# A change to a kernel

A Trainium2 kernel in raw Bass. Each change is traced through the code before it is run; then its result is given, and at the end why.

## The inputs

From the reference program:

~~~python
D_MODEL = 1024
BATCH = 1
SEQ = 512
DEPTH = 1
N_META = 16
CONV_WIDTH = D_MODEL
CONV_KERNEL = 31
RWKV_HEAD = 64
RWKV_HEADS = D_MODEL // RWKV_HEAD
RWKV_WIDTH = RWKV_HEADS * RWKV_HEAD
DECAY_LORA = 64
ICLR_LORA = 64
GATE_LORA = 160
D_FF = 2816
FFN_KERNEL = 3
ALPHA = (2.0 * DEPTH) ** 0.25
BETA = (8.0 * DEPTH) ** -0.25
LN_EPS = 1e-5
GN_EPS = 64e-5
N_RWKV_COLS = 3 * RWKV_WIDTH + DECAY_LORA + ICLR_LORA + GATE_LORA
N_IN = 2 * CONV_WIDTH + N_RWKV_COLS + 2 * D_MODEL
_first_inputs = first_inputs
_narrow_inputs = first_inputs
DEPTH_2 = 2
GRID_W = 64
CTX_LEN = 256
BRANCH_W = 512
NA_HEADS = 8
NA_DH = BRANCH_W // NA_HEADS
NA_WIN_R = 8
NA_WIN_C = 16
DA_HEADS = 4
DA_DH = 64
DA_VD = 2 * DA_DH
DA_QK = DA_HEADS * 2 * DA_DH
GM_GROUPS = 4
GM_CHUNK = 128
GM_GW = BRANCH_W // GM_GROUPS
N_BRANCH = 3
N_EXPERTS = 16
EC_CAPACITY = 2
EXPERT_FF = 1024
Q_BLOCK = 128
ROPE_THETA = 10000.0
ROPE_AXIS = DA_DH // 2
N_MOD = 6
EPS = 1e-6
KV_COLS = sum(KV_SIZES)
def setup_inputs(seed=0):
    out = dict(first_inputs(seed))
    for name, value in second_inputs(seed + 1).items():
        if name != "x":
            out[name + "_2"] = value
    return out
def setup_inputs(seed=0):
    import zlib
    import numpy as np
    out = dict(_drawn_inputs(seed))
    spreads = {}
    factors = {'ctx_2': 4.238,
     'b_ada_2': 6.24,
     'g_norm1_2': 8.0,
     'g_norm2_2': 8.0,
     'na_rpb_2': 8.0,
     'da_lam_q1_2': 8.0,
     'da_lam_k1_2': 8.0,
     'da_lam_q2_2': 8.0,
     'da_lam_k2_2': 39.652,
     'da_subln_g_2': 8.0,
     'gm_ln_g_2': 8.0,
     'gm_ln_b_2': 8.0,
     'gm_b_s_2': 8.0}
    for name, (base, spread) in spreads.items():
        noise = np.random.default_rng([zlib.crc32(name.encode()), seed]).standard_normal(out[name].shape)
        drawn = base * np.exp(spread * noise) if base else spread * noise
        out[name] = jnp.asarray(drawn.astype(out[name].dtype))
    for name, factor in factors.items():
        out[name] = (out[name] * factor).astype(out[name].dtype)
    return out
~~~

## The kernel

This version passes the check below. Parts that the changes do not touch are left out, as marked.

~~~python
from contextlib import ExitStack
import numpy as np
import concourse.bass as bass
from concourse import mybir
F32 = mybir.dt.float32
U32 = mybir.dt.uint32
ALU = mybir.AluOpType
ACT = mybir.ActivationFunctionType
AX = mybir.AxisListType
ds = bass.ds
P = 128
D = 1024
KT = D // P
N_META = 16
SEQ = 512
T1 = N_META + SEQ
C1 = T1 // 2
CONV_K = 31
HEADS = 16
HD = 64
# ... lines 21 to 23 left out
CH = 64
PADT = CH - N_META
TP = T1 + PADT
NCH = TP // CH
LEVELS = 6
ALPHA = 2.0 ** 0.25
LN_EPS, GN_EPS, RMS_EPS = 1e-5, 64e-5, 1e-6
# ... lines 31 to 40 left out
    def done(self, n=None):
        self.eng.wait_ge(self.sem, self.n if n is None else n)
# ... lines 43 to 62 left out
GRID_W, WIN_R, WIN_C = 64, 8, 16
ROWS2 = SEQ // GRID_W
P_COLS, NEAR = P // ROWS2, 32
N_BAND = (P_COLS + NEAR - 1) * ROWS2
BW = 512
NA_H, DA_H = 8, 4
N_EXP, EXP_FF = 16, 1024
CAP, CAPC = 2 * SEQ // N_EXP, 2 * CTX // N_EXP
# ... lines 71 to 74 left out
def constants_two():
    i = np.arange(P)
    rot = np.zeros((P, P))
    first = i[i % 32 < 16]
# ... lines 79 to 83 left out
    for block, start in zip((0, 1, edge), starts):
        column = block * P_COLS + i[:, None] // ROWS2
        first = np.clip(column - WIN_C // 2, 0, GRID_W - WIN_C)
# ... lines 87 to 100 left out
class Dense:
    def __init__(self, slabs, tps, kt, chunks, dmas=1, cols=None):
        self.slabs, self.tps, self.kt, self.chunks, self.dmas = slabs, tps, kt, chunks, dmas
        self.cols = cols or tps * P
class Seven(Dense):
    pass
# ... lines 107 to 116 left out
    tile, slot, used, last, step = 0, 0, [0, 0], [0, 0], 0
    for s in stages.values():
        s.tile0, s.slot0, s.used0, s.last0 = tile, slot, list(used), list(last)
        s.pairs = []
# ... lines 121 to 147 left out
        s.tile1 = tile
def build(nc, I, out):
    ctx = ExitStack()
    sems = {}
    def S(name):
        if name not in sems:
            sems[name] = nc.alloc_semaphore(name)
        return sems[name]
    A = ctx.enter_context(nc.sbuf_tensor("arena", [P, 53200], F32))
    PS = ctx.enter_context(nc.psum_tensor("psum", [P, 8, BANK], F32))
    def sb(off, n, p0=0, p1=P):
        return A[p0:p1, off:off + n]
    PAR = 0
# ... lines 161 to 165 left out
    H = RING + 2 * SLOT
    HP = T1 + 1
    CS = H + KT * HP
    R_, K_, V_ = CS + KT * T1, CS + KT * T1 + KT * TP, CS + KT * T1 + 2 * KT * TP
    A_, B_ = V_ + KT * TP, V_ + 2 * KT * TP
    LO = B_ + KT * TP
    PL = LO + 1600
    BNS = LO + 1680
    TMP = BNS + KT * T1
# ... lines 175 to 206 left out
    assert rows <= 712
# ... lines 208 to 210 left out
    X2 = CS
    HB = X2 + KT * T2
    YA, YB, YC = (HB + KT * T2 + n * 4 * T2 for n in range(3))
    QR, KR, VR = (HB + KT * T2 + (3 + n) * 4 * T2 for n in range(3))
# ... lines 215 to 217 left out
    ROT, O128, WIN = 1280, 1408, 1536
    CNT, TOK = WIN + 3 * NEAR, WIN + 3 * NEAR + 4
    PICK = TOK + SEQ
    N_CONST2 = PICK + N_EXP - ROT
# ... lines 222 to 227 stand in the diff
                nc.dram_tensor("moe_c", (CTX, D), F32, kind="Internal").ap()]
    two, shifted = [(0, C1), (C1, C1)], [(-1, C1 + 1), (C1 - 1, C1 + 1)]
    st = {
# ... lines 231 to 237 stand in the diff
    apart = [(0, CTX), (CTX, SEQ)]
    for l in range(DEPTH2):
        q = everything if l < DEPTH2 - 1 else xs_only
        nt = T2 // P if l < DEPTH2 - 1 else SEQ // P
        st[f"u{l}"] = Dense(1, 4, KT, q)
        st[f"v{l}"] = Dense(1, nt, KT, [(0, BW)], cols=BW)
        st[f"ka{l}"] = Dense(1, 4, KT, apart)
        st[f"va{l}"] = Dense(1, T2 // P, KT, [(0, BW)], cols=BW)
        st[f"qa{l}"] = Dense(1, 4, KT, apart if l < DEPTH2 - 1 else xs_only)
        st[f"kb{l}"] = Dense(1, 4, KT, everything)
        st[f"vb{l}"] = Dense(1, T2 // P, KT, [(0, BW)], cols=BW)
        st[f"qb{l}"] = Dense(1, 4, KT, q)
        for b in range(3):
            st[f"merge{b}{l}"] = Merge(KT, BW // P)
        st[f"out{l}"] = Seven(2, 4, KT, q)
    plan(st)
    FULL0, FREE0 = 16, 2
# ... lines 255 to 258 left out
    def stream(sp, name, src, pre=(), beside=None):
        s = st[name]
        for sem, v in pre:
            sp.wait_ge(sem, v)
        def one(n, u):
            q = (s.slot0 + u) % 2
            if isinstance(n, int) and n < 2:
                if s.last0[q]:
                    sp.wait_ge(S("acc_full"), FULL0 + s.last0[q])
            else:
                sp.wait_ge(S("acc_full"), (n - 1) * s.tps + (FULL0 + s.tile0))
            for dst, ap in src(n, slot[q]):
                sp.dma_start(dst, ap).then_inc(S(f"w_in{q}"), 16)
            if beside:
                beside(n)
        loop(sp, s.slabs, one, straight=beside is not None)
    def loop(eng, n, one, straight=False):
# ... lines 276 to 278 left out
        pairs = (n - head) // 2
# ... lines 280 to 285 left out
    def products(pe, name, rhs, pre=(), width=None, depth=None, beside=None, first=None):
        s = st[name]
        for sem, v in pre:
            pe.wait_ge(sem, v)
        def one(n, u):
            q = (s.slot0 + u) % 2
            w = w_slab(s)(q)
            pe.wait_ge(S(f"w_in{q}"), (n - u) * (8 * s.dmas) + 16 * (s.used0[q] + s.dmas))
            for j in range(s.tps):
                region = (s.tile0 + u * s.tps + j) % 2
                m = width[j] if width else P
                pe.wait_ge(S("acc_free"), n * s.tps + (s.tile0 + j + 1 + (FREE0 - 2)))
                for c, (c0, cn) in enumerate(s.chunks):
                    for k in range(s.kt):
                        kp = depth[k] if depth else P
                        if first and isinstance(n, int) and n == 0 and j == 0 and c == 0:
                            pe.wait_ge(*first(k))
                        mm = pe.matmul(PS[0:m, 2 * region + c, 0:cn], w[0:kp, k, j * P:j * P + m], rhs(k, c0, cn),
                                       start=(k == 0), stop=(k == s.kt - 1))
                mm.then_inc(S("acc_full"), 1)
                if beside:
                    beside(n * s.tps + j)
        loop(pe, s.slabs, one, straight=beside is not None)
    def take(act, name, evac, pre=(), width=None, free=None, after=None, beside=None):
        s = st[name]
        for sem, v in pre:
            act.wait_ge(sem, v)
        def one(n, u):
            if free:
                free(n)
            for j in range(s.tps):
                region = (s.tile0 + u * s.tps + j) % 2
                m = width[j] if width else P
                act.wait_ge(S("acc_full"), n * s.tps + (s.tile0 + j + 1 + FULL0))
                acc = PS[0:m, 2 * region:2 * region + len(s.chunks), 0:max(cn for _, cn in s.chunks)]
                evac(n * s.tps + j, acc, u * s.tps + j).then_inc(S("acc_free"), 1)
                if beside:
                    beside(n * s.tps + j)
            if after:
                after(n, u)
        loop(act, s.slabs, one, straight=beside is not None)
    M1, M2, M6, M5, M7, M3 = range(1, 7)
# ... lines 328 to 342 left out
    def seven_first_sums(eng, tt, p, sums):
        block = seven_landed(eng, p)
        s1, s2 = sums(p)
        tt(s1, block(1, 0), block(1, 1), ALU.add).then_inc(S("sv_sum"), 1)
        eng.wait_ge(S("sv_sum"), 4 * p.g + S1)
        tt(s2, s1, block(0, 0), ALU.subtract).then_inc(S("sv_sum"), 1)
        tt(block(1, 0), block(0, 0), block(1, 0), ALU.subtract).then_inc(S("sv_sum"), 1)
    def seven_last_sum(eng, tt, p, sums):
        a12 = seven_landed(eng, p)(0, 1)
# ... lines 352 to 371 stand in the diff
        block = seven_landed(pe, p, second=False)
        s1, s2 = sums(p)
        ready = t0 if callable(t0) else lambda i: (S("sv_t"), t0 + i)
        def product(bank, w, v, fresh, k0=None):
            for k in range(h):
                if k0 is not None and first:
                    pe.wait_ge(*first(k0 + k))
                tile = v[k] if isinstance(v, list) else v[:, k, :]
                mm = pe.matmul(PS[:, bank, 0:cn], w[:, k, :], tile, start=fresh and k == 0, stop=k == h - 1,
                               skip_group_check=not fresh)
            return mm
        pe.wait_ge(S("acc_free"), free - 1)
        product(a, block(0, 0), x(0, 0), True, 0).then_inc(S("sv_pe"), 1)
        product(b, block(0, 1), x(1, 0), True, h).then_inc(S("sv_pe"), 1)
        if between:
            between()
        pe.wait_ge(S("sv_sum"), 4 * p.g + S2)
        pe.wait_ge(S("sv_cp"), 3 * p.g + P_DONE)
        pe.wait_ge(*ready(2))
        product(a, s2, t(2), False).then_inc(S("sv_pe"), 1)
        pe.wait_ge(S("acc_free"), free)
        product(c, s1, t(1), True).then_inc(S("sv_pe"), 1)
        pe.wait_ge(S("sv_sum"), 4 * p.g + S3)
# ... lines 395 to 400 stand in the diff
        pe.wait_ge(S("acc_free"), free + 1)
        pe.wait_ge(*ready(4))
        product(a, block(1, 1), t(4), False).then_inc(S("acc_full"), 2)
    def seven_copy(act, p, made, dst, cn, free=None):
        a, b, c = seven_banks(p)
        if free:
            act.wait_ge(*free)
        act.wait_ge(S("sv_pe"), 6 * p.g + made)
        nc.scalar.activation(dst, PS[:, c if made == M5 else a, 0:cn], ACT.Copy).then_inc(S("sv_cp"), 1)
    def seven_last(eng, p):
        eng.wait_ge(S("acc_full"), FULL0 + p.tile + 2)
        eng.wait_ge(S("sv_c"), 2 * p.g + 2)
        return seven_banks(p)[0]
    def seven_c11(dve, p, m1, cn, out):
        b = seven_banks(p)[1]
        dve.wait_ge(S("sv_pe"), 6 * p.g + M2)
        dve.wait_ge(S("sv_cp"), 3 * p.g + P_DONE)
        nc.vector.tensor_tensor(out, m1, PS[:, b, 0:cn], ALU.add).then_inc(S("sv_c"), 1)
    def seven_c22(dve, p, m5, cn, out):
        a = seven_banks(p)[0]
        dve.wait_ge(S("sv_pe"), 6 * p.g + M7)
        dve.wait_ge(S("sv_cp"), 3 * p.g + V_DONE)
        nc.vector.tensor_tensor(out, m5, PS[:, a, 0:cn], ALU.add).then_inc(S("acc_free"), 1)
    def seven_c12(dve, p, u2, cn, out):
        c = seven_banks(p)[2]
        dve.wait_ge(S("sv_pe"), 6 * p.g + M3)
        nc.vector.tensor_tensor(out, u2, PS[:, c, 0:cn], ALU.add).then_inc(S("sv_c"), 1)
    def taken(name, n=None):
        s = st[name]
        return S("acc_free"), FREE0 + s.tile0 + (s.tile1 - s.tile0 if n is None else n)
    def at(off, n, p0=0, p1=P):
        return A[p0:p1, off:off + n] if isinstance(off, int) else A[p0:p1, ds(off, n)]
    def halves(ap):
        return ap.rearrange("p (c n) -> p c n", c=2)
    ln_n = {"pe": 0, "act": 0, "dve": 0}
    SQ, RSTD = TMP, TMP + 1536
    LNB = [SQ, RSTD]
    def stat(b, t):
        return PS[:, b:b + 2, 0:t // 2]
    def ln_pe(pe, x, t, pre, center=True):
        n = ln_n["pe"]
        ln_n["pe"] += 1
        for sem, v in pre:
# ... lines 444 to 457 left out
    def ln_dve(dve, step, x, xn, t, eps, center=True, pre=()):
# ... lines 459 to 470 left out
        rstd = at(LNB[1], t)
# ... lines 472 to 500 left out
    total, base = {}, {}
    LNB2 = [SCR + 4096, SCR + 4096 + 2 * T2]
    dve_steps = [0]
    def inc(ins, name, n=1, times=1):
# ... lines 505 to 528 left out
    def layer(l):
# ... lines 530 to 546 left out
        LAM, LAMS = TAIL + 160, TAIL + 416
        BAND, RPB, RPT = YB, YB + 2 * N_BAND, YB + 2 * N_BAND + P
# ... lines 549 to 561 left out
        VSH = YB + 2 * BW
# ... lines 563 to 631 left out
        slabs = [(0, 0, 0), (0, 0, 1), (0, 1, 0), (0, 1, 1)]
        for e in range(N_EXP):
            slabs += [(e + 1, 0, 0), (e + 1, 0, 1), (e, 2, 0), (e, 2, 1), (e + 1, 1, 0), (e + 1, 1, 1)]
        slabs = [x for x in slabs if x[0] < N_EXP]
# ... lines 636 to 681 left out
            sp.wait_ge(S("acc_full"), FULL0 + st[f"out{l}"].tile1)
# ... lines 683 to 718 left out
        def _(pe):
# ... lines 720 to 727 left out
                    pe.wait_ge(S("acc_free"), s.tile0 + n + 1 + FREE0 - 2)
# ... lines 729 to 775 left out
            def neighbours():
# ... lines 777 to 804 left out
                def gather(n):
# ... lines 806 to 811 left out
                    if not own:
                        first = VR + (2 + b // 3 * 2) * BW if b in (0, 3) else VSH + (b - 1) * BW
# ... lines 814 to 919 left out
            for n, p in enumerate(out7):
                if n == 0:
                    pe.wait_ge(S("merge"), merge_n(2, 2))
                    seven_products(pe, p, sums7, m7, m7_t, hn, tm0, between=shift_beside,
                                   first=lambda k: (S("merge"), merge_n(2, 2 if k < KT // 2 else 4)))
# ... lines 925 to 966 left out
            def turn_rows(src, done):
                for k in range(KT):
                    c0 = src + k // 4 * BW
# ... lines 970 to 1117 left out
        def _(act):
            def modulated(sg, sh, k, spans):
                for v, (c0, cn) in spans:
                    ins = nc.scalar.activation(at(hb(k) + c0, cn), at(hb(k) + c0, cn), ACT.Identity,
                                               bias=mod(sh, k, v), scale=at(sg + 2 * k + v, 1))
                return ins
            both = [(1, (0, CTX)), (0, (CTX, SEQ))]
            ln_act(act, xk, hb, T2, lambda k: modulated(SG1, 0, k, both), center=False,
                   pre=[(S("mod_ready"), base.get("mod_ready", 0) + 1)])
# ... lines 1127 to 1145 left out
            for a in range(2):
                for q in range(4):
                    r, first = slice(32 * q, 32 * q + 32), WIN_R - 1 - 4 * a - q
                    ins = nc.scalar.activation(A[r, RPT + a * HD:RPT + a * HD + HD].rearrange("p (h k) -> p h k", h=NA_H),
# ... lines 1150 to 1158 left out
            def neighbours():
# ... lines 1160 to 1165 left out
                def power(n):
                    own = na[n][1]
                    wt(act, "na_max", n + 1)
                    for h in range(2):
                        x = at(NA_S(n) + h * BW, CTX if own else BW)
                        inc(nc.scalar.activation(x, PS[:, 2 * (n % 2) + h, 0:CTX] if own else x, ACT.Exp,
                                                 bias=at(cell(n, 0) + h, 1), accum_out=at(cell(n, 1) + h, 1)), "na_e")
# ... lines 1173 to 1179 left out
                def take_out(n):
# ... lines 1181 to 1183 left out
                    if own:
                        ins = nc.scalar.activation(at(YA + i * T2 + b * P, P), src, ACT.Copy)
                    else:
                        ins = nc.scalar.activation(by_column(YA + i * T2 + CTX)[:, b * P_COLS:(b + 1) * P_COLS, :],
# ... lines 1188 to 1279 left out
            def scale_x(i):
                k = order7[i]
                act.wait_ge(S("acc_free"), FREE0 + out7[i // 2].tile + 2)
# ... lines 1283 to 1285 left out
                for v, (c0, cn) in spans:
                    ins = nc.scalar.activation(at(hb(k) + c0, cn), at(xk(k) + c0, cn), ACT.Copy, scale=at(SG2 + 2 * k + v, 1))
# ... lines 1288 to 1330 left out
            def take_rows(dst, turned, n, done):
                wt(act, turned, n + 1)
                for k in range(KT):
                    ins = nc.scalar.activation(at(dst + k * P, P), PS[:, 6 + k // 4, k % 4 * P:k % 4 * P + P], ACT.Identity,
                                               bias=at(SHIFT + k % 4 * 4 + k // 4 * 2 + (done == "xsc"), 1))
# ... lines 1336 to 1343 left out
            def take_hidden(e):
                b, turned = 3 * (e % 2), HID[e % 2] + HIDT
                wt(act, "hid_turned", e + 1)
                ins = nc.scalar.activation(at(turned, BW).rearrange("p (h c s) -> p c h s", h=2, s=CAP),
                                           PS[:, b, :].rearrange("p (c h s) -> p c h s", c=4, h=2), ACT.Copy)
                if not last:
                    parts = PS[0:HD, b + 2, :].rearrange("p (c h q s) -> p c h q s", c=4, h=2, q=2)
                    for q in range(2):
                        dst = at(turned + BW, CTX, q * HD, q * HD + HD).rearrange("p (h c s) -> p c h s", h=2, s=CAPC)
                        ins = nc.scalar.activation(dst, parts[:, :, :, q, :], ACT.Copy)
                inc(ins, "hid_taken")
            def take_ye(e):
# ... lines 1356 to 1363 left out
                for c in range(2):
                    r = slice(c * HD, c * HD + HD)
                    ins = nc.scalar.activation(at(ye + c * BW, BW, u * HD, u * HD + HD), PS[r, b + 1, :], ACT.Copy,
                                               scale=at(gate, 1, c * HD, c * HD + HD))
                inc(ins, "ye")
                if not last:
# ... lines 1370 to 1372 left out
                    for c in range(4):
                        r = slice(c * 32, c * 32 + 32)
                        ins = nc.scalar.activation(at(yec + c * CTX, CTX, q * 32, q * 32 + 32),
# ... lines 1376 to 1472 left out
        def _(dve):
# ... lines 1474 to 1531 left out
            ins = V.tensor_reduce(at(LAMS, 2), at(LAM, 4 * HD).rearrange("p (n m c) -> p n m c", m=2, c=HD)[:, :, 0, :],
# ... lines 1533 to 1538 left out
            for t in range(4):
                wt(dve, "bias_made", t + 1)
                made = PS[:, 4 + t, :].rearrange("p (j h k) -> p j h k", j=8, h=NA_H)
# ... lines 1542 to 1700 left out
                        V.tensor_tensor(x, PS[:, a, 0:hn], gate_at(hi % 4, 0), ALU.mult).then_inc(S("acc_free"), 1)
                        if b:
                            dve.wait_ge(S("acc_free"), FREE0 + p.tile + 2)
# ... lines 1704 to 1707 left out
            def into_x(src, tile, c, last_of=None):
                for v, c0, cn in kinds7(c):
                    x = at(xk(tile) + q0 + c * hn + c0, cn)
                    ins = V.scalar_tensor_tensor(out=x, in0=src[:, c0:c0 + cn], scalar=mod(2, tile, v), in1=x,
# ... lines 1712 to 1743 left out
            sums = PS[:, 6:8, 0:nt // 2 * 32].rearrange("p h (t e) -> p h t e", e=32)
            two = lambda ap: ap.rearrange("p (h t) e -> p h t e", h=2)
# ... lines 1746 to 1804 left out
            def hidden(e):
# ... lines 1806 to 1808 left out
                ins = V.tensor_tensor(at(hid, BW), at(hid, BW), PS[:, b + 1, :], ALU.mult)
                if not last:
                    wt(dve, "siluc", e + 1)
                    ins = V.tensor_tensor(at(hid + BW, CTX), at(hid + BW, CTX), PS[:, b + 2, CTX:2 * CTX], ALU.mult)
# ... lines 1813 to 1858 left out
    hk = lambda k: H + k * HP + 1
# ... lines 1860 to 1882 left out
    N_GATE = 2 * KT
    gate_st = [FREE + (3 + n) * T1 for n in range(4)]
    gate_w = [RING + st["lora_up"].slot0 * SLOT + (n + 1) * D for n in range(3)]
    gate_dram = nc.dram_tensor("gate_tiles", (N_GATE, P, T1), F32, kind="Internal").ap()
    CVS = BNS
    NH = KT * CH
    W_MB, W_MK, W_BT, W_KT, W_VT, W_XT = ([RING + o + u * n for u in range(2)] for o, n in (
# ... lines 1890 to 1892 left out
    GUP = [TMP + 7 * NH, LO, W_MK[(NCH - 2) % 2]]
# ... lines 1894 to 1913 left out
    UP_T, UP_S = CS, DOWN_S[1][1]
# ... lines 1915 to 1917 left out
    assert UP_C + 3 * C1 <= F_ and F_ + FT * T1 <= RAW and RAW + (FT + HALF) * P <= DOWN_W[0]
    assert UP_S + HALF * P + 2 * C1 <= DOWN_T and DOWN_T4[-1] + C1 <= 53200
    ffn7 = st["ffn_up"].pairs
# ... lines 1921 to 1927 left out
    down7 = st["ffn_down"].pairs
    for n, p in enumerate(down7):
        p.second = DOWN_W[n % 2], f"w_second{n % 2}", 16 * (n // 2 + 1)
    tiles_of = lambda off: at(off, HALF * C1).rearrange("p (k t) -> p k t", t=C1)
    down_x = lambda j, c: at(F_ + j * HALF * T1, HALF * T1).rearrange("p (k t) -> p k t", t=T1)[:, :, c * C1:c * C1 + C1]
    down_t = lambda i: (tiles_of(DOWN_T), tiles_of(DOWN_T + HALF * C1), down_x(0, 1), [at(o, C1) for o in DOWN_T4])[i - 1]
# ... lines 1934 to 1939 stand in the diff
    block.__enter__()
    @block.sync
    def _(sp):
        sp.dma_start(A[:, IDN:IDN + N_CONST], I["const1"]).then_inc(S("const_in"), 16)
# ... lines 1944 to 1955 left out
        def slabs(w, first):
            wv = w.rearrange("(k p) n -> p k n", p=P)
            def src(n, dst):
                c0 = n * (4 * P) + first
                ap = wv[:, :, c0:c0 + 4 * P] if isinstance(n, int) else wv[:, :, ds(c0, 4 * P)]
                return [(dst[:, 0:KT * 4 * P].rearrange("p (k n) -> p k n", k=KT), ap)]
            return src
# ... lines 1963 to 1979 left out
        stream(sp, "lora", lambda n, dst: [(
            dst[:, 0:KT * 384].rearrange("p (k n) -> p k n", k=KT)[:, :, 0:n_lora],
            w_in.rearrange("(k p) n -> p k n", p=P)[:, :, 5 * D:5 * D + n_lora])], beside=lora_beside)
        stream(sp, "rkv", slabs(w_in, 2 * D), beside=rkv_beside)
        stream(sp, "lora_up", lambda n, dst: [(dst[0:HD, 0:D], I["w_decay_up"][0]), (dst[HD:P, 0:D], I["a_up"][0])])
        def gate_slab(g):
            c0 = 2 * D + 3360 + g * P
            sp.dma_start(at(gate_w[g % 3], D).rearrange("p (k n) -> p k n", k=KT),
                         w_in.rearrange("(k p) n -> p k n", p=P)[:, :, c0:c0 + P]).then_inc(S(f"gate_in{g % 3}"), 16)
        for g in range(3):
            gate_slab(g)
        for g in range(N_GATE):
# ... lines 1992 to 1994 left out
            sp.wait_ge(S("gate_taken"), g + 1)
            sp.dma_start(gate_dram[g], at(gate_st[g % 4], T1)).then_inc(S(f"gate_out{g % 4}"), 16)
        sp.wait_ge(S("prep_done"), KT)
        sp.dma_start(at(GUP[0], D), I["g_up"][0][0:P, :]).then_inc(S("g_up_in"), 16)
# ... lines 1999 to 2013 stand in the diff
        up = I["ffn_up"][0].rearrange("(k p) n -> p k n", p=P)
        def ffn_src(n, dst):
            dst = dst.rearrange("p (k h n) -> p k h n", k=KT, h=2)
            cut = lambda c0: up[:, :, c0:c0 + 2 * P] if isinstance(n, int) else up[:, :, ds(c0, 2 * P)]
            return [(dst[:, :, h, :], cut(n * (2 * P) + h * D_FF)) for h in range(2)]
        sp.wait_ge(S("res1"), KT)
        sp.dma_start(at(RAW, 2 * D).rearrange("p (t c) -> p t c", t=2),
                     I["ctx_2"][0].rearrange("(t p) c -> p t c", p=P)).then_inc(S("ctx_in"), 16)
        stream(sp, "ffn_up", ffn_src)
# ... lines 2023 to 2025 left out
        for n, p in enumerate(down7):
            if n == 0:
                down_tile(at(p.second[0], FT * P), 1).then_inc(S(p.second[1]), 16)
                sp.wait_ge(S("acc_full"), FULL0 + st["ffn_down"].last0[p.q])
            elif n == 1:
                sp.wait_ge(S("acc_full"), FULL0 + st["ffn_down"].last0[p.q])
            else:
                sp.wait_ge(S("acc_full"), FULL0 + down7[n - 2].tile + 2)
# ... lines 2034 to 2047 left out
    def _(pe):
        pe.nop().then_inc(S("acc_full"), FULL0)
# ... lines 2050 to 2248 left out
            pe.wait_ge(S("acc_free"), FREE0 + st["g_up"].tile0 + i - 1)
# ... lines 2250 to 2290 left out
        def gn_sum(i):
            if i:
                pe.wait_ge(S("gn_cent"), i)
            else:
                pe.wait_ge(S("wk_oe"), NCH)
                pe.wait_ge(S("wk_ke"), NCH)
                pe.wait_ge(S("wk_be"), NCH)
            for c in range(2):
                mm = pe.matmul(PS[:, 4 + c, 0:C1], mean_h, at(R_ + i * TP + PADT + c * C1, C1), start=True, stop=True)
            mm.then_inc(S("gn_sum"), 1)
# ... lines 2301 to 2307 stand in the diff
        def gn_beside(t):
            if t + 1 < KT:
                gn_squares(t + 1)
            if t + 2 < KT:
                gn_sum(t + 2)
        for i in range(3, 5):
            g_up_tile(i)
        gn_sum(0)
        g_up_tile(5)
        g_up_tile(6)
# ... lines 2318 to 2326 stand in the diff
        pe.wait_ge(S("ctx_in"), 16)
        for k in range(KT):
            for t in range(2):
                tr = pe.transpose(PS[:, 4 + k // 2, k % 2 * CTX + t * P:k % 2 * CTX + t * P + P],
                                  at(RAW + t * D + k * P, P), ident)
            tr.then_inc(S("ctx_turned"), 1)
        for n, p in enumerate(down7):
            seven_products(pe, p, down_sums, down_x, down_t, C1, down_ready,
                           first=None if n else lambda k: (S("ffn_f"), k + 1))
        ln_pe(pe, hk, T1, [(S("res2"), KT), (S("ctx_taken"), KT - 2)])
    @block.scalar
    def _(act):
        act.nop().then_inc(S("acc_free"), FREE0)
        act.wait_ge(S("rows_turned"), 1)
        n0 = min(n_par, 4) * P
        nc.scalar.activation(sb(PAR, n0), PS[:, 0, 0:n0], ACT.Copy).then_inc(S("par_act"), 1)
        nc.scalar.activation(sb(PAR + n0, n_par * P - n0), PS[:, 1, 0:n_par * P - n0], ACT.Copy).then_inc(S("par_act"), 1)
        act.wait_ge(S("par_act"), 2)
        act.nop().then_inc(S("par_ready"), 1)
        for k in range(KT):
            b = 2 + k % 2 * 2
            act.wait_ge(S("x_turned"), k + 1)
            nc.scalar.activation(sb(hk(k) + N_META, SEQ), PS[:, b, :], ACT.Copy).then_inc(S("x_taken"), 1)
            nc.scalar.activation(sb(hk(k), N_META), PS[:, b + 1, 0:N_META], ACT.Copy).then_inc(S("x_taken"), 1)
# ... lines 2351 to 2392 left out
            act.wait_ge(S("acc_full"), FULL0 + st["lora"].tile0 + n + 1)
# ... lines 2394 to 2419 left out
        for i in range(KT):
# ... lines 2421 to 2429 left out
            nc.scalar.activation(at(t_[7], T1), at(t_[7], T1), ACT.Sqrt).then_inc(S("prep_sq"), 1)
# ... lines 2431 to 2438 left out
        def take_g_up(i):
            region = (st["g_up"].tile0 + i) % 2
            act.wait_ge(S("acc_full"), FULL0 + st["g_up"].tile0 + i + 1)
            nc.scalar.activation(halves(at(i * T1 + A_, T1)), PS[:, 2 * region:2 * region + 2, 0:C1], ACT.Copy)\
                .then_inc(S("acc_free"), 1)
        act.wait_ge(S("wk_g"), 1)
        for c in range(-1, NCH):
            n, now, ahead = c + 1, c >= 0, c + 1 < NCH
            if now:
                chunk_take(sb(W_W, NH), 6, "wk_w", c, "wk_we")
# ... lines 2449 to 2451 left out
            if ahead:
                join_take(n, 1)
                chunk_take(sb(W_VT[n % 2], NH), 4, "wk_tv", n, "wk_ve")
                join_take(n, 2)
            if now:
                act.wait_ge(S("wk_o"), c + 1)
                nc.scalar.activation(in_chunk(R_, c), PS[:, 7, :].rearrange("p (i t) -> p i t", t=CH), ACT.Copy)\
                    .then_inc(S("wk_oe"), 1)
            if ahead:
                join_take(n, 3)
                join_take(n, 4)
                chunk_take(sb(W_BT[n % 2], NH), 5, "wk_tb", n, "wk_be")
                chunk_take(sb(W_KT[n % 2], NH), 4, "wk_tk", n, "wk_ke")
                join_take(n, 5)
        def gn_square(i):
            act.wait_ge(S("gn_cent"), i + 1)
            if i >= 2:
# ... lines 2469 to 2476 stand in the diff
            nc.scalar.activation(y, y, ACT.Identity, bias=pc("lnx_b", i), scale=pc("lnx_g", i)).then_inc(S("gn_aff"), 1)
        def gn_beside(t):
            if t < KT - 1:
                gn_affine(t)
            if t + 2 < KT:
# ... lines 2482 to 2488 stand in the diff
        gn_square(0)
        for i in range(5, 8):
# ... lines 2491 to 2502 stand in the diff
        def ffn_silu(m):
            act.wait_ge(S("ffn_conv"), 2 * m + 2)
            v = at(up_conv(m, 1), T1)
            nc.scalar.activation(v, v, ACT.Silu).then_inc(S("ffn_silu"), 1)
        act.wait_ge(S("ffn_zero"), 1)
        for m, p in enumerate(ffn7):
            for made, part in zip((M1, M6, M5), up_parts):
                seven_copy(act, p, made, part, C1)
            if m:
                ffn_silu(m - 1)
            a = seven_last(act, p)
            if m >= 2:
                act.wait_ge(S("ffn_conv"), 2 * (m - 2) + 2)
            nc.scalar.activation(up_half(m, 1, 0), PS[:, a, 0:C1], ACT.Copy).then_inc(S("acc_free"), 1)
# ... lines 2517 to 2523 left out
        for n, p in enumerate(down7):
# ... lines 2525 to 2529 left out
            nc.scalar.activation(at(down_out(n, 1), C1), PS[:, a, 0:C1], ACT.Copy).then_inc(S("acc_free"), 1)
# ... lines 2531 to 2536 left out
    def _(pool):
        pool.wait_ge(S("x_taken"), 2 * KT)
        pool.wait_ge(S("rows_turned"), 1)
        nc.gpsimd.memset(A[:, R_:R_ + 3 * KT * TP].rearrange("p (i t) -> p i t", t=TP)[:, :, 0:PADT], 0.0)\
# ... lines 2541 to 2543 left out
        def up_weights():
            for p in ffn7:
                seven_first_sums(pool, nc.gpsimd.tensor_tensor, p, up_sums)
                seven_last_sum(pool, nc.gpsimd.tensor_tensor, p, up_sums)
        for n in range(NCH):
# ... lines 2549 to 2553 left out
            nc.gpsimd.tensor_tensor(by_head(W_XT[z]), known, over_heads(sb(LVL, CH), KT), ALU.mult).then_inc(S("wk_xt0m"), 1)
            pool.wait_ge(S("wk_xt0m"), n + 1)
            nc.gpsimd.tensor_tensor(by_head(W_XT[z]), by_head(W_XT[z]), over_heads(sb(EYE, CH), KT), ALU.add)\
                .then_inc(S("wk_xt0"), 1)
            for level in range(2, LEVELS):
                if JOINS * n + level > 2:
# ... lines 2560 to 2565 stand in the diff
        step = Step(dve, S("dve_step"))
        nc.vector.memset(sb(PST, n_par * P), 0.0).then_inc(S("rows_zero"), 1)
        nc.vector.memset(sb(ASC, KT * 32), 0.0).then_inc(S("ada_zero"), 1)
# ... lines 2569 to 2574 stand in the diff
            dve.wait_ge(*taken("glu_g", k + 1))
            x = at(ak(k) + CONV_K - 1, T1)
            nc.vector.tensor_tensor(x, x, at(B_ + k * T1, T1), ALU.mult).then_inc(S("glu"), 1)
        step.done()
# ... lines 2579 to 2589 left out
        def conv_center():
            dve.wait_ge(S("cv_sum"), 1)
            for k in range(KT):
                nc.vector.tensor_tensor(halves(at(ck(k), T1)), halves(at(ck(k), T1)), stat(4, T1), ALU.subtract)\
                    .then_inc(S("cv_cent"), 1)
        def conv_norm():
            rstd = at(RSTD, T1)
            dve.wait_ge(S("cv_sq_sum"), 1)
            nc.vector.tensor_scalar(halves(rstd), stat(6, T1), LN_EPS, None, ALU.add).then_inc(S("cv_var"), 1)
# ... lines 2599 to 2601 left out
            for k in range(KT):
                nc.vector.tensor_tensor(at(ck(k), T1), at(ck(k), T1), rstd, ALU.mult).then_inc(S("cv_norm"), 1)
        for n in range(N_MIX):
# ... lines 2605 to 2608 left out
            nc.vector.scalar_tensor_tensor(
                out=halves(mix_at(n)), in0=PS[0:mix_rows(n), 2 * r:2 * r + 2, 0:C1], scalar=at(col["mu"] + mix_mu(n), 1, 0, mix_rows(n)),
                in1=halves(mix_at(n)), op0=ALU.mult, op1=ALU.add).then_inc(S("acc_free"), 1)
# ... lines 2612 to 2622 left out
        V = nc.vector
# ... lines 2624 to 2672 left out
        def start_join(n):
            z = n % 2
            if n >= 2:
                dve.wait_ge(S("wk_o"), n - 1)
# ... lines 2677 to 2684 left out
            V.tensor_tensor(by_head(W_X), by_head(W_X), over_heads(sb(EYE, CH), KT), ALU.add).then_inc(S("wk_x0"), 1)
# ... lines 2686 to 2692 left out
        def join_x(n, level):
            dve.wait_ge(S("wk_xp"), 4 * n + level)
            V.tensor_copy(sb(W_X, NH), PS[:, 2, :]).then_inc(S("wk_xe"), 1)
        for c in range(-1, NCH):
# ... lines 2697 to 2704 left out
            if now:
                dve.wait_ge(S("wk_u"), c + 1)
                V.tensor_copy(sb(W_U, NH), PS[:, 7, :]).then_inc(S("wk_ue"), 1)
# ... lines 2708 to 2712 left out
            if now and ahead:
                dve.wait_ge(S("wk_gp"), c + 1)
                V.tensor_tensor(sb(W_G, NH), sb(W_G, NH), PS[:, 6, :], ALU.add).then_inc(S("wk_ga"), 1)
            if ahead:
                join_x(n, 4)
            if now and ahead:
                dve.wait_ge(S("wk_ga"), c + 1)
                decay = A[:, PL:PL + KT * NCH].rearrange("p (i c) -> p i c", c=NCH)[:, :, c:c + 1]
# ... lines 2721 to 2726 stand in the diff
        def gn_center(i):
            dve.wait_ge(S("gn_sum"), i + 1)
            V.tensor_tensor(halves(gn_y(i)), halves(gn_y(i)), PS[:, 4:6, 0:C1], ALU.subtract).then_inc(S("gn_cent"), 1)
        def gn_gated(i):
            dve.wait_ge(S("gn_aff"), i + 1)
            step(V.tensor_tensor(gn_y(i), gn_y(i), at(BNS + i * T1, T1), ALU.add))
# ... lines 2733 to 2769 stand in the diff
        token_sum(1, 0, up_x, up_t)
        dve.wait_ge(S("ln_out"), 2 * KT)
        for n in (2, 3, 4):
            token_sum(n, 0, up_x, up_t)
# ... lines 2774 to 2776 left out
        def ffn_taps(m):
            dve.wait_ge(S("sv_c"), 2 * ffn7[m].g + 2)
            dve.wait_ge(S("acc_free"), FREE0 + ffn7[m].tile + 2)
# ... lines 2780 to 2791 left out
        def down_token_sums(m):
            b1, b2 = (at(F_ + m * T1 + c * C1, C1) for c in range(2))
            dve.wait_ge(S("ffn_f"), m + 1)
            if m < HALF:
                V.tensor_tensor(down_t(1)[:, m, :], b2, b1, ALU.subtract).then_inc(S("down_t"), 1)
            else:
                k = m - HALF
                dve.wait_ge(S("down_t"), k + 1)
                V.tensor_tensor(down_t(2)[:, k, :], b2, down_t(1)[:, k, :], ALU.subtract).then_inc(S("down_t"), 1)
                V.tensor_tensor(down_t(3)[:, k, :], b2, down_t(3)[:, k, :], ALU.subtract).then_inc(S("down_t"), 1)
# ... lines 2802 to 2834 left out
                    dve.wait_ge(S("acc_free"), FREE0 + p.tile + 2)
# ... lines 2836 to 2838 left out
        ln_dve(dve, step, hk, hk, T1, LN_EPS, pre=[(S("res2"), KT)])
# ... lines 2840 to 2867 left out
~~~

## The check

Each version is built for the chip and then run in the instruction-level simulator with its race detector on. The run must end, and the outputs must be finite and agree with the reference within bounds. A version can fail by a data race, a semaphore race, a deadlock, NaN or inf, wrong values, a read of memory that it has not written, or a refusal by the build. The simulator fills memory that was never written with NaN and refuses most reads of bytes that still belong to an earlier tile.

## Change 1, to the kernel above

~~~diff
--- before.py
+++ after.py
@@ -222,6 +222,7 @@
     MODS = [PAR + 712, PAR + 808]
     SG1, SG2, LAMC, SUBC = PAR + 904, PAR + 920, PAR + 936, PAR + 938
     OMU = PAR + 940
+    EPS = PAR + 1000
     h2_dram = [nc.dram_tensor("h2_x", (SEQ, D), F32, kind="Internal").ap(),
                nc.dram_tensor("h2_c", (CTX, D), F32, kind="Internal").ap()]
     sum_dram = [nc.dram_tensor("moe_x", (SEQ, D), F32, kind="Internal").ap(),
@@ -231,7 +232,7 @@
         "glu_a": Dense(2, 4, KT, two), "glu_g": Dense(2, 4, KT, two),
         "lora": Dense(1, 3, KT, shifted), "rkv": Dense(6, 4, KT, shifted), "lora_up": Dense(1, 0, 1, two, dmas=2),
         "g_up": Dense(1, 8, 2, two, dmas=0),
-        "conv_out": Dense(2, 4, KT, two), "rwkv_out": Dense(2, 4, KT, two), "w_o": Dense(2, 4, KT, two),
+        "conv_out": Seven(2, 4, KT, two), "rwkv_out": Seven(2, 4, KT, two), "w_o": Seven(2, 4, KT, two),
         "ffn_up": Seven(11, 4, KT, two, dmas=2), "ffn_down": Seven(4, 2, FT, two, cols=P),
     }
     everything, xs_only = [(0, T2 // 2), (T2 // 2, T2 // 2)], [(CTX, SEQ)]
@@ -352,20 +353,35 @@
         eng.wait_ge(S("sv_sum"), 4 * p.g + S2)
         eng.wait_ge(S("sv_pe"), 6 * p.g + M2)
         tt(a12, a12, sums(p)[1], ALU.subtract).then_inc(S("sv_sum"), 1)
-    def token_sum(n, t0, x, t):
+    def tile_sums(k, n, x, t, done):
+        tt, h = nc.vector.tensor_tensor, KT // 2
+        tile = lambda i: t(i)[:, k % h, :]
+        if k < h:
+            tt(tile(1), x(0, 1)[:, k, :], x(0, 0)[:, k, :], ALU.subtract).then_inc(S(done), 1)
+        else:
+            b21, b22 = x(1, 0)[:, k - h, :], x(1, 1)[:, k - h, :]
+            nc.vector.wait_ge(S(done), h)
+            tt(tile(2), b22, tile(1), ALU.subtract).then_inc(S(done), 1)
+            tt(tile(3), b22, x(0, 1)[:, k - h, :], ALU.subtract).then_inc(S(done), 1)
+            nc.vector.wait_ge(S(done), h + 3 * (n - h) + 1)
+            tt(tile(4), b21, tile(2), ALU.subtract).then_inc(S(done), 1)
+    def tile_sums_ready(done):
+        h = KT // 2
+        return lambda i: (S(done), (0, h, 4 * h - 2, 4 * h - 1, 4 * h)[i])
+    def token_sum(n, t0, x, t, done="sv_t"):
         tt = nc.vector.tensor_tensor
         if n == 1:
             ins = tt(t(1), x(0, 1), x(0, 0), ALU.subtract)
         elif n == 2:
-            nc.vector.wait_ge(S("sv_t"), t0 + 1)
+            nc.vector.wait_ge(S(done), t0 + 1)
             ins = tt(t(2), x(1, 1), t(1), ALU.subtract)
         elif n == 3:
             ins = tt(t(3), x(1, 1), x(0, 1), ALU.subtract)
         else:
-            nc.vector.wait_ge(S("sv_t"), t0 + 2)
+            nc.vector.wait_ge(S(done), t0 + 2)
             ins = tt(t(4), x(1, 0), t(2), ALU.subtract)
-        ins.then_inc(S("sv_t"), 1)
-    def seven_products(pe, p, sums, x, t, cn, t0, first=None, between=None):
+        ins.then_inc(S(done), 1)
+    def seven_products(pe, p, sums, x, t, cn, t0, first=None, between=None, late=None):
         h = p.kt // 2
         a, b, c = seven_banks(p)
         free = FREE0 + p.tile
@@ -395,6 +411,8 @@
         pe.wait_ge(S("sv_cp"), 3 * p.g + Q_DONE)
         pe.wait_ge(*ready(3))
         product(a, block(1, 0), t(3), False).then_inc(S("sv_pe"), 1)
+        if late:
+            late()
         pe.wait_ge(S("sv_sum"), 4 * p.g + S4)
         pe.wait_ge(S("sv_cp"), 3 * p.g + V_DONE)
         product(c, block(0, 1), x(1, 1), False).then_inc(S("sv_pe"), 1)
@@ -1934,6 +1952,37 @@
     down_ready = lambda i: (S("down_t"), (0, HALF, 3 * HALF - 1, 3 * HALF, 4 * HALF)[i])
     down_sums = lambda p: [at(o, HALF * P).rearrange("p (k n) -> p k n", n=P) for o in DOWN_S[(p.g - down7[0].g) % 2]]
     down_out = lambda n, i: DOWN_O + (2 * (n % 2) + i) * T1
+    conv7, rwkv7, w_o7 = (st[n].pairs for n in ("conv_out", "rwkv_out", "w_o"))
+    PROJ_S = K_ + KT * T1
+    PROJ_T = PROJ_S + 4 * KT // 2 * P
+    PROJ_C, PROJ_T4 = PROJ_T + 2 * KT // 2 * C1, TMP + 2064
+    assert PROJ_C + 3 * C1 <= A_ and PROJ_T4 + KT // 2 * C1 <= GUP[0]
+    GATES = [K_, CS]
+    kt4 = lambda off: at(off, KT // 2 * C1).rearrange("p (k t) -> p k t", t=C1)
+    kt_half = lambda base, pitch: lambda j, c: at(base + j * KT // 2 * pitch, KT // 2 * pitch)\
+        .rearrange("p (k t) -> p k t", t=pitch)[:, :, c * C1:c * C1 + C1]
+    conv_x, rwkv_x, w_o_x = kt_half(CS, T1), kt_half(R_ + PADT, TP), kt_half(B_, T1)
+    conv_t = lambda i: (kt4(PROJ_T), kt4(PROJ_T + KT // 2 * C1), conv_x(0, 1), kt4(PROJ_T4))[i - 1]
+    w_o_t = lambda i: (kt4(PROJ_T), kt4(PROJ_T + KT // 2 * C1), w_o_x(0, 1), kt4(PROJ_T4))[i - 1]
+    rwkv_t = lambda i: (kt4(B_ + KT * T1), kt4(B_ + KT * T1 + KT // 2 * C1), rwkv_x(0, 1), kt4(BNS + T1))[i - 1]
+    proj_sums = lambda p: [at(PROJ_S + (2 * (p.g % 2) + i) * 4 * P, 4 * P).rearrange("p (k n) -> p k n", n=P) for i in range(2)]
+    proj_parts = [at(PROJ_C + i * C1, C1) for i in range(3)]
+    proj_tile = lambda n, i: n // 2 * 4 + n % 2 + 2 * i
+    proj_order = [proj_tile(n, i) for n in range(4) for i in range(2)]
+    proj_half = lambda base, n, i, c: at(base + proj_tile(n, i) * T1 + c * C1, C1)
+    def proj_adds(dve, base, n, p):
+        seven_c11(dve, p, proj_parts[0], C1, proj_half(base, n, 0, 0))
+        seven_c22(dve, p, proj_parts[2], C1, proj_half(base, n, 1, 1))
+        seven_c12(dve, p, proj_parts[1], C1, proj_half(base, n, 0, 1))
+    def proj_copies(act, base, n, p, beside=()):
+        for i, (made, part) in enumerate(zip((M1, M6, M5), proj_parts)):
+            seven_copy(act, p, made, part, C1)
+            if beside and i == 0:
+                beside[0](2 * n)
+        if beside:
+            beside[0](2 * n + 1)
+        a = seven_last(act, p)
+        nc.scalar.activation(proj_half(base, n, 1, 0), PS[:, a, 0:C1], ACT.Copy).then_inc(S("acc_free"), 1)
     def in_chunk(off, c):
         return A[:, off:off + KT * TP].rearrange("p (i t) -> p i t", t=TP)[:, :, c * CH:c * CH + CH]
     block = nc.Block()
@@ -1999,15 +2048,20 @@
         sp.dma_start(at(GUP[1], BW, 0, 32), I["g_up"][0][P:, 0:BW]).then_inc(S("g_up_in"), 16)
         sp.wait_ge(S("wk_o"), NCH - 1)
         sp.dma_start(at(GUP[2], BW, 0, 32), I["g_up"][0][P:, BW:]).then_inc(S("g_up_in"), 16)
+        def gates_half(h):
+            sp.dma_start(at(GATES[h], KT * T1).rearrange("p (g t) -> p g t", t=T1),
+                         gate_dram[h * KT:(h + 1) * KT].rearrange("g p t -> p g t")).then_inc(S(f"gates_in{h}"), 16)
         def gates_back(n):
             if n == 0:
                 for q in range(4):
                     sp.wait_ge(S(f"gate_out{q}"), 16 * N_GATE // 4)
-                for h in range(2):
-                    sp.dma_start(at(K_ + h * KT * T1, KT * T1).rearrange("p (g t) -> p g t", t=T1),
-                                 gate_dram[h * KT:(h + 1) * KT].rearrange("g p t -> p g t")).then_inc(S("gates_in"), 16)
+                gates_half(0)
+        def gates_more(n):
+            if n == 0:
+                sp.wait_ge(S("acc_full"), FULL0 + st["conv_out"].tile1)
+                gates_half(1)
         stream(sp, "conv_out", slabs(I["w_conv_out"][0], 0), pre=[(S("wk_o"), NCH)], beside=gates_back)
-        stream(sp, "rwkv_out", slabs(I["w_rwkv_out"][0], 0))
+        stream(sp, "rwkv_out", slabs(I["w_rwkv_out"][0], 0), beside=gates_more)
         stream(sp, "w_o", slabs(I["w_o"][0], 0))
         sp.wait_ge(S("gn_o"), KT)
         sp.dma_start(A[:, ROT:ROT + N_CONST2], I["const2"][:, 0:N_CONST2]).then_inc(S("const2_in"), 16)
@@ -2301,7 +2355,7 @@
         def gn_squares(i):
             pe.wait_ge(S("gn_sq"), i + 1)
             if i:
-                pe.wait_ge(S("gn_var"), i)
+                pe.wait_ge(S("gn_sd"), i)
             for c in range(2):
                 mm = pe.matmul(PS[:, 6 + c, 0:C1], mean_h, at(SQ + i % 2 * T1 + c * C1, C1), start=True, stop=True)
             mm.then_inc(S("gn_sum2"), 1)
@@ -2318,9 +2372,15 @@
         gn_squares(0)
         gn_sum(1)
         g_up_tile(7)
-        products(pe, "conv_out", lambda k, c0, cn: at(CS + k * T1 + c0, cn), beside=gn_beside)
-        products(pe, "rwkv_out", lambda k, c0, cn: at(R_ + k * TP + PADT + c0, cn), [(S("gn_o"), KT)])
-        products(pe, "w_o", lambda k, c0, cn: at(B_ + k * T1 + c0, cn), first=lambda k: (S("merged"), k + 1))
+        for n, p in enumerate(conv7):
+            seven_products(pe, p, proj_sums, conv_x, conv_t, C1, lambda i: (S("conv_t"), i),
+                           between=lambda: gn_beside(2 * n), late=lambda: gn_beside(2 * n + 1))
+        for n, p in enumerate(rwkv7):
+            seven_products(pe, p, proj_sums, rwkv_x, rwkv_t, C1, tile_sums_ready("rwkv_t"),
+                           first=None if n else lambda k: (S("gn_o"), k + 1))
+        for n, p in enumerate(w_o7):
+            seven_products(pe, p, proj_sums, w_o_x, w_o_t, C1, tile_sums_ready("w_o_t"),
+                           first=None if n else lambda k: (S("merged"), proj_order.index(k) + 1))
         ln_pe(pe, hk, T1, [(S("res1"), KT)])
         for m, p in enumerate(ffn7):
             seven_products(pe, p, up_sums, up_x, up_t, C1, 0, first=None if m else ln_tile(1))
@@ -2469,8 +2529,10 @@
                 act.wait_ge(S("gn_sum2"), i - 1)
             nc.scalar.activation(at(SQ + i % 2 * T1, T1), at(R_ + i * TP + PADT, T1), ACT.Square).then_inc(S("gn_sq"), 1)
         def gn_root(i):
-            act.wait_ge(S("gn_var"), i + 1)
-            nc.scalar.activation(at(RSTD, T1), at(RSTD, T1), ACT.Sqrt).then_inc(S("gn_sd"), 1)
+            act.wait_ge(S("gn_sum2"), i + 1)
+            if i:
+                act.wait_ge(S("gn_norm"), i)
+            nc.scalar.activation(halves(at(RSTD, T1)), PS[:, 6:8, 0:C1], ACT.Sqrt, bias=sb(EPS, 1)).then_inc(S("gn_sd"), 1)
         def gn_affine(i):
             y = at(R_ + i * TP + PADT, T1)
             act.wait_ge(S("gn_norm"), i + 1)
@@ -2482,7 +2544,7 @@
                 gn_square(t + 2)
             if t + 1 < KT:
                 gn_root(t + 1)
-            if t == KT - 2:
+            if t == KT - 1:
                 gn_affine(KT - 1)
         for i in range(3, 5):
             take_g_up(i)
@@ -2491,12 +2553,12 @@
             take_g_up(i)
         gn_square(1)
         gn_root(0)
-        take(act, "conv_out", lambda i, acc, j: nc.scalar.activation(halves(at(i * T1 + B_, T1)), acc, ACT.Copy),
-             beside=gn_beside)
-        take(act, "rwkv_out", lambda i, acc, j: nc.scalar.activation(halves(at(i * T1 + A_, T1)), acc, ACT.Copy),
-             pre=[(S("gn_o"), KT)])
-        take(act, "w_o", lambda i, acc, j: nc.scalar.activation(halves(at(i * T1 + A_, T1)), acc, ACT.Copy),
-             pre=[(S("merged"), KT)])
+        for n, p in enumerate(conv7):
+            proj_copies(act, B_, n, p, beside=[gn_beside])
+        for n, p in enumerate(rwkv7):
+            proj_copies(act, A_, n, p)
+        for n, p in enumerate(w_o7):
+            proj_copies(act, A_, n, p)
         affine = lambda n: lambda k: nc.scalar.activation(
             at(hk(k), T1), at(hk(k), T1), ACT.Identity, bias=pc(n + "_b", k), scale=pc(n + "_g", k))
         ln_act(act, hk, hk, T1, affine("ln1"))
@@ -2560,6 +2622,9 @@
                     pool.wait_ge(S("wk_y"), JOINS * n + level - 2)
                 nc.gpsimd.tensor_tensor(by_head(W_AL[level % 2]), known, over_heads(sb(LVL + level * CH, CH), KT), ALU.mult)\
                     .then_inc(S("wk_al"), 1)
+        for p in (*conv7, *rwkv7, *w_o7):
+            seven_first_sums(pool, nc.gpsimd.tensor_tensor, p, proj_sums)
+            seven_last_sum(pool, nc.gpsimd.tensor_tensor, p, proj_sums)
         up_weights()
     @block.vector
     def _(dve):
@@ -2569,6 +2634,8 @@
         nc.vector.memset(A[:, H:H + KT * HP].rearrange("p (k t) -> p k t", t=HP)[:, :, 0:1], 0.0).then_inc(S("h_zero"), 1)
         dve.wait_ge(S("par_ready"), 1)
         nc.vector.tensor_scalar(at(OMU, N_MIX), at(col["mu"], N_MIX), -1.0, 1.0, ALU.mult, ALU.add).then_inc(S("omu"), 1)
+        step(nc.vector.memset(sb(EPS, 1), GN_EPS))
+        step.done()
         ln_dve(dve, step, hk, hk, T1, LN_EPS)
         step(nc.vector.memset(A[:, A_:A_ + KT * AW].rearrange("p (i t) -> p i t", t=AW)[:, :, 0:CONV_K - 1], 0.0))
         for k in range(KT):
@@ -2721,6 +2788,9 @@
                 V.tensor_tensor(by_head(W_G), by_head(W_G), decay.to_broadcast([P, KT, CH]), ALU.mult).then_inc(S("wk_g"), 1)
             if ahead:
                 join_y(n, 5)
+        dve.wait_ge(S("wk_o"), NCH)
+        for n in range(1, 5):
+            token_sum(n, 0, conv_x, conv_t, "conv_t")
         dve.wait_ge(S("wk_oe"), NCH)
         gn_y = lambda i: at(R_ + i * TP + PADT, T1)
         rstd = at(RSTD, T1)
@@ -2733,37 +2803,59 @@
             step.done()
             dve.wait_ge(*taken("g_up"))
             V.tensor_tensor(gn_y(i), gn_y(i), at(A_ + i * T1, T1), ALU.mult).then_inc(S("gn_o"), 1)
+        def rwkv_sums(i):
+            dve.wait_ge(S("gn_o"), i + 1)
+            tile_sums(i, i, rwkv_x, rwkv_t, "rwkv_t")
         gn_center(0)
         for i in range(KT):
             if i + 1 < KT:
                 gn_center(i + 1)
-            dve.wait_ge(S("gn_sum2"), i + 1)
-            if i:
-                dve.wait_ge(S("gn_norm"), i)
-            V.tensor_scalar(halves(rstd), PS[:, 6:8, 0:C1], GN_EPS, None, ALU.add).then_inc(S("gn_var"), 1)
             dve.wait_ge(S("gn_sd"), i + 1)
             step(V.reciprocal(rstd, rstd))
             step.done()
             V.tensor_tensor(gn_y(i), gn_y(i), rstd, ALU.mult).then_inc(S("gn_norm"), 1)
             if i:
                 gn_gated(i - 1)
+            if i >= 2:
+                rwkv_sums(i - 2)
+            if i >= 2 and i % 2 == 0:
+                proj_adds(dve, B_, i // 2 - 1, conv7[i // 2 - 1])
         gn_gated(KT - 1)
-        dve.wait_ge(S("gates_in"), 32)
-        for i in range(KT):
-            dve.wait_ge(*taken("conv_out", i + 1))
-            y = at(B_ + i * T1, T1)
-            step(V.tensor_tensor(y, y, at(K_ + i * T1, T1), ALU.mult))
-        for i in range(KT):
-            dve.wait_ge(*taken("rwkv_out", i + 1))
-            z = at(A_ + i * T1, T1)
-            step(V.tensor_tensor(z, z, at(K_ + (KT + i) * T1, T1), ALU.mult))
-            step.done()
-            y = at(B_ + i * T1, T1)
-            V.tensor_tensor(y, y, z, ALU.add).then_inc(S("merged"), 1)
-        for i in range(KT):
-            dve.wait_ge(*taken("w_o", i + 1))
-            V.scalar_tensor_tensor(out=at(hk(i), T1), in0=at(hk(i), T1), scalar=ALPHA, in1=at(A_ + i * T1, T1),
-                                   op0=ALU.mult, op1=ALU.add).then_inc(S("res1"), 1)
+        rwkv_sums(KT - 2)
+        rwkv_sums(KT - 1)
+        proj_adds(dve, B_, 3, conv7[3])
+        def proj_tile_done(p, i):
+            if i == 0:
+                dve.wait_ge(S("sv_c"), 2 * p.g + 2)
+            else:
+                dve.wait_ge(S("acc_free"), FREE0 + p.tile + 2)
+        dve.wait_ge(S("gates_in0"), 16)
+        for n, p in enumerate(conv7):
+            for i in range(2):
+                proj_tile_done(p, i)
+                k = proj_tile(n, i)
+                y = at(B_ + k * T1, T1)
+                step(V.tensor_tensor(y, y, at(GATES[0] + k * T1, T1), ALU.mult))
+        dve.wait_ge(S("gates_in1"), 16)
+        for n, p in enumerate(rwkv7):
+            proj_adds(dve, A_, n, p)
+            for i in range(2):
+                proj_tile_done(p, i)
+                k = proj_tile(n, i)
+                z, y = at(A_ + k * T1, T1), at(B_ + k * T1, T1)
+                step(V.tensor_tensor(z, z, at(GATES[1] + k * T1, T1), ALU.mult))
+                step.done()
+                V.tensor_tensor(y, y, z, ALU.add).then_inc(S("merged"), 1)
+            for i in range(2):
+                dve.wait_ge(S("merged"), 2 * n + i + 1)
+                tile_sums(proj_tile(n, i), 2 * n + i, w_o_x, w_o_t, "w_o_t")
+        for n, p in enumerate(w_o7):
+            proj_adds(dve, A_, n, p)
+            for i in range(2):
+                proj_tile_done(p, i)
+                k = proj_tile(n, i)
+                V.scalar_tensor_tensor(out=at(hk(k), T1), in0=at(hk(k), T1), scalar=ALPHA, in1=at(A_ + k * T1, T1),
+                                       op0=ALU.mult, op1=ALU.add).then_inc(S("res1"), 1)
         V.memset(A[:, UB:UB + 4 * UW].rearrange("p (i t) -> p i t", t=UW)[:, :, 0:FFN_K - 1], 0.0).then_inc(S("ffn_zero"), 1)
         ln_dve(dve, step, hk, hk, T1, LN_EPS, pre=[(S("res1"), KT)])
         dve.wait_ge(S("ln_out"), KT + 4)
~~~

### Trace

1. Diff by hunk.
- `EPS = PAR + 1000`: a new column.
- `conv_out`, `rwkv_out`, `w_o` become `Seven`: four pairs each.
- `tile_sums`, `tile_sums_ready`, a `done` name for `token_sum`, a `late` hook in `seven_products`.
- New `PROJ_*` buffers, `GATES`, pair helpers `proj_adds` and `proj_copies`.
- sync: gates in two halves, `gates_in0` and `gates_in1`.
- tensor: `gn_squares` waits `gn_sd`; three pair loops.
- scalar: `gn_root` reads PSUM 6:8 with a bias; copies per pair.
- gpsimd: sums for 12 pairs.
- vector: EPS memset, token sums, gating by pairs.

2. Space. With KT*T1 = 4224, KT*TP = 4608, C1 = 264, A_ = K_+9216. `PROJ_S` = K_+4224, 2048 wide; `PROJ_T` = K_+6272, 2112 wide; `PROJ_C` = K_+8384, ending K_+9176, below A_. `GATES[0]` ends at K_+4224, exactly where `PROJ_S` begins. `PROJ_T4` = TMP+2064..3120; RSTD is TMP+1536..2064 and `GUP[0]` TMP+3584. No overlap among these. `GATES[1]` = CS is 4224 wide and ends at R_.

3. Does `rwkv_t` overlap live data? t1 and t2 fill B_+4224..6336. LO = B_+4608, PL = B_+6208, BNS = B_+6288, so t2 tile 3 covers BNS columns 0..47, and t1 covers `GUP[1]` at LO. t1 is first written by `rwkv_sums(0)` at i=2, after `gn_gated(1)` waited `taken("g_up")`, so the matmuls on `GUP[1]` are over. t2 tile 3 comes with k=7, after `gn_o` 8; BNS tile 0 was read by `gn_gated(0)`. t4 is BNS+528..1584, tiles 1 and 2, first written at k=4 after `gn_o` 5. These three overlaps are ordered by waits.

4. Old contents of V_ and TMP. `token_sum(..., "conv_t")` follows `dve.wait_ge(S("wk_o"), NCH)`, and `stream(sp, "conv_out", ..., pre=[(S("wk_o"), NCH)])` holds the weights, hence the gpsimd sums, behind the same count. The last chunk makes no state update (`if now and ahead`). The complete list of W_ readers is left out; the printed last use of W_U feeds `wk_o`.

5. `tile_sums` counts, h=4. Calls 0..3 give 4 increments; call n>=4 waits 4, makes tile 2 and tile 3, then waits 4+3(n-4)+1: n=4 gives 5, n=5 gives 8, n=7 gives 14. That is tile 2's increment each time. The end is 16; `tile_sums_ready` gives (4, 14, 15, 16), matching the last t2, t3 and t4. For `w_o`, `proj_order` is 0,2,1,3,4,6,5,7, so the first four calls have k<h. t3 overwrites x(0,1), which no product reads: `product` takes x(0,0), x(1,0), x(1,1) and the t tiles. Its source tile is read by t1 before the `wait_ge(S(done), h)`.

6. Does the interleave of normalisation and pairs deadlock? Pair 0: tensor issues M1, M2, then `gn_beside(0)`: `gn_squares(1)` needs `gn_sq` 2 and `gn_sd` 1, both given before the pair loop on scalar; `gn_sum(2)` needs `gn_cent` 2, given at vector i=0. Scalar copies M1, then `gn_beside(0)`: affine 0 needs `gn_norm` 1 (i=0), square 2 needs `gn_cent` 3 (i=1, after `gn_sum` 3), root 1 needs `gn_sum2` 2. All are available. Vector i=1 then ends with `gn_aff` 1.

7. Pair 0 continued. Vector i=2 opens with `gn_center(3)`, needing `gn_sum(3)`, which sits in `late` after M7. M7 needs the M6 copy, which scalar makes after `gn_beside(0)`; it needs no vector work beyond conv_t and what the waits of `gn_beside(0)` ask for. `late`: squares 2 needs `gn_sq` 3 and `gn_sd` 2, both there. Scalar copies M5, then affine 1, square 3 and root 2 proceed; vector reaches `proj_adds(conv7[0])`, c22 releases the final product, and `seven_last` passes. The cycle opens.

8. Middle and last. Pair 2: i=6 needs `gn_sum` 8, from `late` t=5. Pair 3: i=7 needs `gn_sd` 8, from root 7 in `gn_beside(6)`, fed by squares 7 in `between`; `gn_gated(7)` needs `gn_aff` 8, now at t=7 after the M5 copy, which needs only pair 2 released. That release is in i=6. Then `proj_adds(..., 3, ...)` finishes. No circular wait.

9. `proj_parts` is single-buffered. Can the next M1 copy overwrite a part still being read? Scalar passes `seven_last` only with `sv_c` 2g+2 (c11 and c12 finished) and acc_full, which tensor raises after waiting `free + 1` (c22 finished). Every reader is done before scalar goes on.

10. `proj_sums` has two slots. Pair g+2 writes after gpsimd's `seven_last_sum` of g+1, which waited M2 of g+1; the Trainium skill's TensorE page states that MATMULs complete in program order, so pair g's products are done. Each pair gives four `sv_sum`, in g order.

11. PSUM. `seven_banks` is left out. The printed `ctx_turned` transposes go into banks 4..7 between two Seven stages with no acc_free wait, which fits pairs in 0..3, while gn uses 4..7. The pairs add 12 to g and tile counts after `w_o` are unchanged; `conv_out` starts 24 tiles before `ffn_up`, so any parity or four-cycle agrees at the entry from Dense. `gn_squares(i)` waits `gn_sd` i, so root's read of 6:8 is over before the next write. ScalarE may read PSUM in fp32.

12. EPS. Written by vector `memset` with `step.done()` before all later vector increments that scalar waits on. OMU occupies 940 onward and MODS end at 904; what begins past 1000 is left out. `Sqrt(in + bias)` with GN_EPS equals the removed add then Sqrt; RSTD reuse is guarded by `gn_norm` i.

13. Gates. `gates_half(1)` writes CS after `FULL0 + conv_out.tile1`, when every conv product is complete and conv_t 4 was waited on. It is issued after rwkv slab 0, which conv does not need. Each half has its own semaphore, waited at 16.

14. A_ and B_. Rwkv results write A_ over g_up values: tensor waits `gn_o` up to 8 in pair 0, and both writers depend on its products. `w_o` results write A_ again behind `merged` 8. Conv halves in B_: tile i=1 waits acc_free tile+2 for scalar's c21; `step.done()` covers the gated y before the add. `res1` now counts tiles in another order, and the printed waits use KT.

15. Values. c11 = M1+M2, c12 = (M1+M6) + (M5+M3), c22 = M5 + (M1+M6+M7), c21 the final bank a; `proj_tile` 0,2,1,3 pairs columns n%2 and n%2+2 as the four-tile slab lays them out. Block layout is left out, but `out` uses the same Seven(2, 4, KT).

16. Weighing: no printed line gives a fault. The riskiest access is the single-buffered `proj_parts`, closed by `seven_last`'s waits together with `free + 1`; next is `rwkv_t` over LO and BNS, closed by `gn_o` and `taken("g_up")`. The remaining doubt is in unseen bank and column maps. The forecast is a pass.

Verdict before the run: it passes the check (chance of passing: 79 in 100).

### Result

The version passed the check. It also gave the right result on a Trainium2 chip.

## Why change 1 passed

A near version deadlocked:

~~~text
DeadlockException: Deadlock detected!
simulate(): machine quiescent with 10 timeline(s) still parked — deadlock:
  Core 0: DVE waits for an instruction of its own.
  The program has branches, so an instruction said to be still to come may never run.
  Core 0: DVE is stuck at I-12051 (TensorTensor, kernel.py:367): w_o_t (Sem199) is 9 and must be >= 11. DVE I-12051 (TensorTensor, kernel.py:367) would add 1, but DVE is stuck at it; 6 more instructions would add to it.
[cut]
~~~

From that version to this one:

~~~diff
--- before.py
+++ after.py
@@ -354,5 +354,5 @@
         eng.wait_ge(S("sv_pe"), 6 * p.g + M2)
         tt(a12, a12, sums(p)[1], ALU.subtract).then_inc(S("sv_sum"), 1)
-    def tile_sums(k, x, t, done):
+    def tile_sums(k, n, x, t, done):
         tt, h = nc.vector.tensor_tensor, KT // 2
         tile = lambda i: t(i)[:, k % h, :]
@@ -364,5 +364,5 @@
             tt(tile(2), b22, tile(1), ALU.subtract).then_inc(S(done), 1)
             tt(tile(3), b22, x(0, 1)[:, k - h, :], ALU.subtract).then_inc(S(done), 1)
-            nc.vector.wait_ge(S(done), h + 3 * (k - h) + 1)
+            nc.vector.wait_ge(S(done), h + 3 * (n - h) + 1)
             tt(tile(4), b21, tile(2), ALU.subtract).then_inc(S(done), 1)
     def tile_sums_ready(done):
@@ -2806,5 +2806,5 @@
         def rwkv_sums(i):
             dve.wait_ge(S("gn_o"), i + 1)
-            tile_sums(i, rwkv_x, rwkv_t, "rwkv_t")
+            tile_sums(i, i, rwkv_x, rwkv_t, "rwkv_t")
         gn_center(0)
         for i in range(KT):
@@ -2849,5 +2849,5 @@
             for i in range(2):
                 dve.wait_ge(S("merged"), 2 * n + i + 1)
-                tile_sums(proj_tile(n, i), w_o_x, w_o_t, "w_o_t")
+                tile_sums(proj_tile(n, i), 2 * n + i, w_o_x, w_o_t, "w_o_t")
         for n, p in enumerate(w_o7):
             proj_adds(dve, A_, n, p)
~~~

The place that the near version broke is `tile_sums`, which is called in two different tile orders. `tile_sums(proj_tile(n, i), 2 * n + i, w_o_x, w_o_t, "w_o_t")` visits the tiles as 0, 2, 1, 3, 4, 6, 5, 7, while its semaphore counts increments in call order. Calls 0 to 3 bring it to 4, and each later call adds 3. Before tile 4 of a call is formed, its tile 2 must have landed, and `nc.vector.wait_ge(S(done), h + 3 * (n - h) + 1)` names that increment by the call number: 5, 8, 11, 14.

The near version had `h + 3 * (k - h) + 1`. Call 4 has k=4 and waits 5, which is met; the count then reaches 7. Call 5 has k=6: tile 2 and tile 3 raise it to 9, but the wait asks for 4+6+1 = 11. The message says exactly this: `w_o_t` "is 9 and must be >= 11". The stuck subtraction would add 1, and k=5 and k=7 would add the "6 more", all behind it on the same queue.

The rule comes from the code and the message: a wait cannot be met by increments that the same in-order engine issues after it. In the order 0 to 7, k equals n.

The trace in hindsight. The forecast was right. Step 5 decided it: it indexed the wait by call ("n=4 gives 5, n=5 gives 8, n=7 gives 14") and listed the `w_o` order 0,2,1,3,4,6,5,7. The recount agrees, as do the totals 4, 14, 15 and 16. The last step ranked `proj_parts` as riskiest; step 9 closes it correctly, but the near failure lay in the count of step 5.

Step 4 says that the printed last use of `W_U` feeds `wk_o`, and the only printed use of `W_U` is the copy that raises `wk_ue`. Steps 4, 11, 12 and 15 partly rested on left-out lines: the `W_` readers, `seven_banks`, the columns after `EPS` and the slab's block layout. The pass shows no fault in the simulated run from those doubts, and the chip's result was right; the unseen lines themselves remain unprinted.

To carry over. When one helper serves loops that visit tiles in different orders, derive each semaphore threshold from the call's position in issue order, not from the tile index, and count the first call where the two differ.
